# A change to a kernel

A Trainium2 kernel in Tile. Each change is traced through the code before it is run; then its result is given, and at the end why.

## The inputs

From the reference program:

~~~python
D_MODEL = 1024
BATCH = 1
SEQ = 1024
DEPTH = 2
HEAD_DIM = 64
NSA_HEADS = 8
NSA_GROUPS = 2
NSA_HPG = NSA_HEADS // NSA_GROUPS
CMP_BLOCK = 32
CMP_STRIDE = 16
CMP_HIDDEN = 256
SEL_BLOCK = 64
N_SEL = 8
WINDOW = 512
FORCE_BONUS = 1e4
DSA_HEADS = 8
IDX_HEADS = 4
IDX_DIM = 64
DSA_TOPK_MAX = 256
Q_BLOCK = 128
N_BUCKETS = 32
T5_MAX_DIST = 128
N_ATTN_HEADS = NSA_HEADS + DSA_HEADS
LRU_WIDTH = 512
LRU_BLOCKS = 8
LRU_BLOCK_DIM = LRU_WIDTH // LRU_BLOCKS
CONV_WIDTH = 4
LRU_C = 8.0
MLSTM_HEADS = 4
MLSTM_DIM = 128
MLSTM_WIDTH = MLSTM_HEADS * MLSTM_DIM
MLSTM_CHUNK = 64
PLE_DIM = 256
RMS_EPS = 1e-6
NEG = -1e30
N_EVEN = (DEPTH + 1) // 2
N_ODD = DEPTH // 2
NSA_WIDTH = NSA_HEADS * HEAD_DIM
DSA_WIDTH = DSA_HEADS * HEAD_DIM
NSA_KV = NSA_GROUPS * HEAD_DIM
ATTN_SPLITS = (NSA_WIDTH, 6 * NSA_KV, 3 * NSA_HEADS, NSA_WIDTH,
               DSA_WIDTH, HEAD_DIM, HEAD_DIM, IDX_HEADS * IDX_DIM, IDX_DIM, IDX_HEADS, DSA_WIDTH)
ATTN_IN = sum(ATTN_SPLITS)
~~~

The reference program's inputs, by name, type and shape:

~~~text
x: float32 [1, 1024, 1024]
p: float32 [2, 1, 1024, 256]
norm_g: float32 [2, 1024]
final_g: float32 [1024]
ple_w: float32 [2, 256, 1024]
ple_gate_w: float32 [2, 1024, 1024]
t5_table: float32 [32, 16]
attn_w_in: float32 [1, 1024, 3292]
attn_w_out: float32 [1, 1024, 1024]
cmp_pos_k: float32 [1, 32, 64]
cmp_w1_k: float32 [1, 2048, 256]
cmp_w2_k: float32 [1, 256, 64]
cmp_pos_v: float32 [1, 32, 64]
cmp_w1_v: float32 [1, 2048, 256]
cmp_w2_v: float32 [1, 256, 64]
rec_w_in: float32 [1, 1024, 3592]
rec_w_out: float32 [1, 1024, 1024]
lru_conv_w: float32 [1, 4, 512]
lru_conv_b: float32 [1, 512]
lru_wa: float32 [1, 8, 64, 64]
lru_ba: float32 [1, 512]
lru_wx: float32 [1, 8, 64, 64]
lru_bx: float32 [1, 512]
lru_lambda: float32 [1, 512]
mlstm_conv_w: float32 [1, 4, 1024]
mlstm_conv_b: float32 [1, 1024]
mlstm_b_i: float32 [1, 4]
mlstm_b_f: float32 [1, 4]
~~~

## The kernel

This version passes the check below. Parts that the changes do not touch are left out, as marked.

~~~python
import math
from contextlib import ExitStack
import numpy as np
import concourse.bass as bass
import concourse.tile as tile
from concourse import mybir
from concourse._compat import with_exitstack
F32 = mybir.dt.float32
F32R = mybir.dt.float32r
BF = mybir.dt.bfloat16
I32 = mybir.dt.int32
AF = mybir.ActivationFunctionType
OP = mybir.AluOpType
AX = mybir.AxisListType
S = 1024
D = 1024
KT = 8
NT = 8
BIG = 1e30
INF = 3e38
AHEAD, MID = 5, 1
EVAC = 2000
LOAD, PREP = 1, 5
GAP = 6
PRI = 0
LATE_Z = ()
TINY = 1.1754943508222875e-38
EPS = 1e-6
C_ID, C_W, C_CM, C_FORCE, C_ANY, C_TRI, C_LAST, C_MLC, C_END = 0, 128, 512, 640, 768, 769, 897, 1025, 1153
def rd(ap):
    return ap.bitcast(F32)
@with_exitstack
def trunk_kernel(ctx: ExitStack, tc: tile.TileContext, a, out):
    nc = tc.nc
    T, V, A, G = nc.tensor, nc.vector, nc.scalar, nc.gpsimd
    const = ctx.enter_context(tc.tile_pool(name="const", bufs=1))
    wq = nc.gpsimd
    h1 = ctx.enter_context(tc.tile_pool(name="h1", bufs=8))
    dram = ctx.enter_context(tc.tile_pool(name="dram", bufs=1, space=bass.MemoryType.DRAM))
    def wide(pool, shape, dt=F32, name="wide"):
        return pool.tile(list(shape), dt, name=name, tag="wide")
    def tmp(dt=F32, name="tmp", shape=(128, 512)):
        return tmpp.tile(list(shape), dt, name=name, tag="tmp")
    def mm2(name="mm2"):
        return psum.tile([128, 1024], F32, name=name, tag="mm", bufs=2)
    def mm1(name="mm1"):
        return psum.tile([128, 512], F32, name=name, tag="m1", bufs=3)
    def mmn(name):
        return psum.tile([128, 512], F32, name=name, tag="n1", bufs=1)
    scopes = {}
    def enter(name, **kw):
        scopes[name] = ExitStack()
        return scopes[name].enter_context(tc.tile_pool(name=name, reuse_waits="tile", **kw))
    def leave(*names):
        for n in names:
            scopes.pop(n).close()
    l0 = enter("l0", bufs=1)
    psum = enter("ps0", bufs=1, space=bass.MemoryType.PSUM)
    xp = enter("xp", bufs=1)
    rel = enter("rel", bufs=4)
    bigp = enter("big", bufs=7)
    wts, stage = enter("wts", bufs=2), 2
    small = enter("small", bufs=1)
    tmpp = enter("tmp0", bufs=5)
    def big(dt=F32, name="big", shape=(128, 1024)):
        return bigp.tile(list(shape), dt, name=name, tag="big")
    def key(dt=F32R, name="key"):
        return l0.tile([128, 1024], dt, name=name, tag="key", bufs=5)
    cst = const.tile([128, 128], F32, name="cst")
    cst0 = l0.tile([128, C_TRI - C_W], F32, name="cst0")
    ident = cst[:, C_ID:C_ID + 128]
    gn = const.tile([128, 3, KT], F32, name="gn")
    ones = const.tile([128, 1], F32, name="ones")
    V.memset(ones, 1.0)
    zero = const.tile([128, 1], F32, name="zero")
    V.memset(zero, 0.0)
    junkc = const.tile([128, 1], F32, name="junkc")
    lo, hi = slice(0, 64), slice(64, 128)
    def split(h, l, src, eng=V):
        A.activation(h, src, AF.Copy)
        eng.tensor_tensor(l, src, rd(h), op=OP.subtract)
    HALF = (slice(0, 512), slice(512, 1024))
    def square_sum(x, acc):
        sq = tmp(name="sq")
        A.activation(sq, x, AF.Square)
        if acc is None:
            return sq
        V.tensor_tensor(sq, acc, sq, OP.add)
        return sq
    def rstd(acc):
        ps = mmn("ps_ss")
        n = 4
        for t in range(n):
            T.matmul(ps[:, t:t + 1], acc[:, t * 128:(t + 1) * 128], ones, start=True, stop=True)
        v = small.tile([128, 3, n], F32, name="rs", bufs=2)
        V.tensor_scalar(v[:, 0], ps[:, :n], 1.0 / D, EPS, op0=OP.mult, op1=OP.add)
        A.activation(v[:, 1], v[:, 0], AF.Sqrt)
        V.reciprocal(v[:, 1], v[:, 1])
        V.tensor_tensor(v[:, 2], v[:, 1], v[:, 1], OP.mult)
        V.tensor_tensor(v[:, 2], v[:, 2], v[:, 0], OP.mult)
        V.tensor_scalar(v[:, 2], v[:, 2], -0.5, 1.5, op0=OP.mult, op1=OP.add)
        V.tensor_tensor(v[:, 1], v[:, 1], v[:, 2], OP.mult)
        r = mmn("ps_rs")
        for t in range(n):
            T.matmul(r[:, t * 128:(t + 1) * 128], v[:, 1, t:t + 1].to_broadcast([128, 128]), ident,
                     start=True, stop=True)
        return v[:, 1], r
    def halves(pool, name):
        w = [wide(pool, (128, 2, 2, 512), F32R, name) for _ in range(KT // 2)]
        return [(w[k // 2][:, k % 2, 0], w[k // 2][:, k % 2, 1]) for k in range(KT)]
    def scaled(x, g, k, h, l):
        A.activation(h, x, AF.Copy, scale=gn[:, g, k:k + 1])
        V.scalar_tensor_tensor(l, x, gn[:, g, k:k + 1], rd(h), op0=OP.mult, op1=OP.subtract)
    def norms(acc, cols, rows, i):
        c, r = rstd(acc)
        V.tensor_copy(cols[:, i * 4:i * 4 + 4], c)
        A.activation(rows[:, HALF[i]], r, AF.Copy)
    def weights(src, shape, dst=None, space=None):
        a, b = shape
        wh, wl = dst or (wts.tile([128, 1024], F32R, name="wh", tag="wh"),
                         wts.tile([128, 1024], F32R, name="wl", tag="wl"))
        step = max(1, 512 // b)
        for i in range(0, a, step):
            m = min(step, a - i) * b
            w = space or wts.tile([128, 512], F32, name="w", tag="w", bufs=stage)
            wq.dma_start(w[:, :m].rearrange("p (a b) -> p a b", b=b), src[:, i:min(a, i + step)])
            split(wh[:, i * b:i * b + m], wl[:, i * b:i * b + m], w[:, :m], G)
        return [(wh[:, i * b:i * b + b], wl[:, i * b:i * b + b]) for i in range(a)]
    def mm3(ps, wh, wl, xh, xl, first, last):
        T.matmul(ps, wh, xh, start=first, stop=False)
        T.matmul(ps, wh, xl, start=False, stop=False)
        T.matmul(ps, wl, xh, start=False, stop=last)
    def proj(src, X, nk=KT, w=None):
        w = w or weights(src, (nk, 128))
        ps = mm2("ps_proj")
        for c, sl in enumerate(HALF):
            for k in range(nk):
                mm3(ps[:, sl], *w[k], *X[c][k], k == 0, k == nk - 1)
        return ps
    def tokens(X, t, k):
        sl = slice(t % 4 * 128, t % 4 * 128 + 128)
        h, l = X[t // 4][k]
        return h[:, sl], l[:, sl]
    def pair(dt=F32R, n=("kh", "kl")):
        return big(dt, n[0]), big(dt, n[1])
    def times_norm(ps, scale=1.0):
        for sl in HALF:
            t = tmp(name="pn")
            V.scalar_tensor_tensor(t, ps[:, sl], scale, nrow[:, sl], op0=OP.mult, op1=OP.mult)
            yield sl, t
    def stack_q(ps, dst):
        for sl, t in times_norm(ps):
            for e in range(2):
                own, oth = slice(e * 64, e * 64 + 64), slice(64 - e * 64, 128 - e * 64)
                A.activation(dst[e][own, sl], t[own], AF.Copy)
                V.tensor_tensor(dst[e][oth, sl], t[own], rd(dst[e][own, sl]), OP.subtract)
    def stack_k(t, own, kh, kl):
        oth = slice(64 - own.start, 128 - own.start)
        A.activation(kh[own], t[own], AF.Copy)
        A.activation(kh[oth], t[own], AF.Copy)
        V.tensor_tensor(kl[own], t[own], rd(kh[own]), OP.subtract)
        V.tensor_tensor(kl[oth], t[own], rd(kh[own]), OP.subtract)
    def stack_hl(t, own, k):
        oth = slice(64 - own.start, 128 - own.start)
        A.activation(k[own], t[own], AF.Copy)
        V.tensor_tensor(k[oth], t[own], rd(k[own]), OP.subtract)
    nc.gpsimd.dma_start(gn, a["gn"])
    nc.gpsimd.dma_start(cst, a["cst"][:, :C_W])
    nc.gpsimd.dma_start(cst0, a["cst"][:, C_W:C_TRI])
    wbx = xp.tile([128, 4224], F32R, name="wbx", tag="x")
    wb = []
    ncol = const.tile([128, NT], F32, name="ncol")
    nrow = const.tile([128, S], F32, name="nrow")
    A.activation(ncol[:, :1], zero, AF.Sqrt)
    X = [halves(h1, "x0") for _ in range(2)]
    xin, win = [], []
    def load_x(i, k):
        x = key(F32, "x") if len(xin) < 5 else big(name="x")
        xin.append(x.rearrange("p (a b) -> p a b", a=2))
        nc.sync.dma_start(xin[-1], a["x"][k:k + 2, :, HALF[i]].rearrange("k p s -> p k s"))
    def load_wb(w, n):
        w = w[:, :n * 348].rearrange("p (a b) -> p a b", a=n)
        nc.sync.dma_start(w, a["wb"][:, len(win):len(win) + n, :])
        win.extend(w[:, j] for j in range(n))
    load_x(0, 0)
    for j in range(2):
        load_wb(wts.tile([128, 512], F32, name="w", tag="w", bufs=stage), 1)
    load_x(0, 2)
    load_wb(small.tile([128, 1024], F32, name="wb", tag="bt"), 2)
# ... lines 190 to 195 left out
    for i in range(2):
        for k in range(KT):
# ... lines 198 to 201 left out
            scaled(xin[4 * i + k // 2][:, k % 2], 0, k, *X[i][k])
        acc = None
        for k in range(KT):
            acc = square_sum(xin[4 * i + k // 2][:, k % 2], acc)
        norms(acc, ncol, nrow, i)
    tok = l0.tile([128, NT, 348], F32, name="tok")
    gate, wi = tok[:, :, 320:344], tok[:, :, 344:]
    banks = [m[:, sl] for m in (mm2("ps_tok"), mm2("ps_tok")) for sl in HALF] + [mm1("ps_tok") for _ in range(3)]
    for t in range(NT):
        ps = banks[t] if t < 7 else mm2("ps_tok")
        for k in range(KT):
            mm3(ps[:, :348], *tokens(X, t, k), *wb[k], k == 0, k == KT - 1)
        A.activation(tok[:, t], ps[:, :348], AF.Copy, scale=ncol[:, t:t + 1])
    A.activation(gate, gate, AF.Sigmoid)
    A.activation(junkc, gate[:, NT - 1, :1], AF.Exp)
    V.tensor_scalar(wi, wi, 0.0625, None, op0=OP.mult)
# ... lines 218 to 227 left out
    xall = xp.tile([128, 4224], F32, name="xall", tag="x")
    mall = l0.tile([128, 4224], BF, name="mall")
    xs, ms = {}, {}
    POOL = ()
    for t in range(2, NT):
# ... lines 233 to 235 left out
        for h in range(4):
            for c in range(0, n, 512):
# ... lines 238 to 243 left out
                r = rel.tile([128, 512], F32, name="relu", tag="relu")
# ... lines 245 to 250 left out
    sm = small.tile([128, 288], F32, name="sm")
# ... lines 252 to 255 left out
    tb = small.tile([96, 16], F32, name="tb")
    tbb = small.tile([97, 16], BF, name="tbb")
    tbp = small.tile([96, 16], BF, name="tbp")
    ohb = small.tile([97, 2, 383], BF, name="ohb", tag="bt")
# ... lines 260 to 266 left out
    bd = dram.tile([16, 128, 385], F32, name="bd")
    bd1 = dram.tile([16, 384], F32, name="bd1")
# ... lines 269 to 276 left out
    biasc = l0.tile([128, 8, 120], F32, name="biasc")
# ... lines 278 to 284 left out
    qd = dram.tile([4, NT, 64, 2, 4, 128], F32, name="qd")
    zd = dram.tile([8, 128, S], F32, name="zd")
    ks, kw = [key(), key()], [key(), key()]
    def keys_of_groups(t, dst, sl):
        stack_hl(t, lo, dst[0][:, sl])
        stack_hl(t, hi, dst[1][:, sl])
    ACT_T = ((2, 7), (2, 5, 7))
    thr = const.tile([128, 2, 6], F32, name="thr")
# ... lines 293 to 295 left out
    cnt = const.tile([128, 6], F32, name="cnt")
    pre = const.tile([128, 6], I32, name="pre")
    cand = const.tile([128, 6], I32, name="cand")
    ncand = const.tile([128, 6], F32, name="ncand")
    keep = const.tile([128, 6], I32, name="keep")
    junk = xp.tile([128, 1024], BF, name="junk")
    junka = xp.tile([128, 1024], mybir.dt.int8, name="junka")
    def count(x, thresh, op, dst):
        V.tensor_scalar(junk[:, :x.shape[1]], x, thresh, None, op0=op, op1=OP.add, accum_out=dst)
    xu = {}
    for t in range(2, NT):
        if t not in ACT_T[0]:
            n = 128 * (t + 1)
            if t == 6 or t == 7 and 6 not in xu:
                xu67 = big(BF, "xu", (128, 2048))
            xu[t] = xu67[:, (t - 6) * 1024:(t - 6) * 1024 + n] if t > 5 else (
                xu[4].tensor if 0 else rel.tile([128, 1024], BF, name="xu", tag="relu")[:, :n])
# ... lines 313 to 316 left out
    for bit in range(30, -1, -1):
# ... lines 318 to 327 left out
    kth = const.tile([128, 6], F32, name="kth")
    V.tensor_scalar(ncand, pre.bitcast(F32), -1.0, None, op0=OP.mult)
    V.tensor_tensor(kth, pre.bitcast(F32), ncand, OP.max)
    V.tensor_scalar(kth, kth, TINY, None, op0=OP.is_ge)
    V.tensor_tensor(kth, kth, pre.bitcast(F32), OP.mult)
    for t in range(2, NT):
        j = slice(t - 2, t - 1)
        n = 128 * (t + 1)
        w = small.tile([128, 1024], F32, name="tk", tag="bt")
# ... lines 337 to 346 left out
    def store_q(c, q2, t0, n):
        for i in range(2):
            for e in range(2):
                nc.sync.dma_start(qd[c // 2, t0:t0 + n, :, i, (c % 2) * 2 + e, :].rearrange("t d q -> d t q"),
                                  rd(q2[i][e * 64:e * 64 + 64, :n * 128]).rearrange("d (t q) -> d t q", t=n))
# ... lines 352 to 358 left out
    def half_proj(ps, c, i, out):
        w = weights(a["wa"][c], (KT, 128))
        for k in range(KT):
            mm3(ps, *w[k], *X[i][k], k == 0, k == KT - 1)
        V.tensor_tensor(out, ps, nrow[:, HALF[i]], OP.mult)
    def z_store(c, sl, t, g, eng=V):
        A.activation(g, t, AF.Tanh, scale=0.5)
        eng.scalar_tensor_tensor(t, g, 1.0, t, op0=OP.add, op1=OP.mult)
        nc.sync.dma_start(zd[c, :, sl], t)
    def z_gate(c):
        if c in LATE_Z:
            ps, t = mm1("ps_z"), tmp(name="zp")
            half_proj(ps, 15 + c, 0, t)
            z_store(c, HALF[0], t, tmp(name="zg"))
        else:
            ps = proj(a["wa"][15 + c], X)
            with tc.high_priority(offset=EVAC):
                for sl, t in times_norm(ps):
                    z_store(c, sl, t, tmp(name="zg"))
# ... lines 378 to 380 left out
    def blocks_of(w, ps):
        src = []
        for g in range(2):
            own = slice(g * 64, g * 64 + 64)
            k2 = big(name="kc2")
            V.tensor_tensor(k2[lo], ps[own], nrow[own], OP.mult)
            A.activation(k2[hi, :1023], k2[lo, 1:], AF.Copy)
            src.append(k2)
# ... lines 389 to 398 left out
    kcs = l0.tile([128, 128], F32R, name="kcs")
    vc2 = l0.tile([128, 2, 128], F32, name="vc2")
# ... lines 401 to 430 left out
    def first_keys(c, dst):
        ps, t = mm1("ps_kw"), small.tile([128, 512], F32, name="kwp", tag="bt")
        half_proj(ps, c, 0, t)
        keys_of_groups(t, dst, HALF[0])
# ... lines 435 to 444 left out
    def pieces(src, space=None):
        w = []
        for i in (0, 4):
            v = wts.tile([128, 2, 512], F32R, name="wf", tag="wf", bufs=2)
            w += weights(src[:, i:i + 4], (4, 128), (v[:, 0], v[:, 1]), space if i else None)
        return w
    psum = enter("ps1", bufs=1, space=bass.MemoryType.PSUM)
    wm = cst0[:, :384]
    def scores(t, g, h, q, keys, k0, far, near, scale, vi):
        n = 128 * (t + 1) - k0
        nf = max(0, 128 * (t - 1) - k0)
        L = small.tile([128, 1024], F32, name="L", bufs=6)
        st = small.tile([128, 4], F32, name="st", bufs=8)
# ... lines 458 to 460 left out
        for c, m in zip(cut, np.diff(cut).tolist()):
            s = psum.tile([128, 512], F32, name="ps_s", tag="s", bufs=3)
            for i in range(2):
                T.matmul(s[:, :m], q[:, i, h, :], keys[:, k0 + c:k0 + c + m], start=i == 0, stop=i == 1)
            for x, y in ((c, min(nf, c + m)), (max(nf, c), c + m)):
# ... lines 466 to 469 left out
                else:
                    pen, view = near[:, x - nf:y - nf], lambda v: v
                V.tensor_tensor_reduce(view(L[:, x:y]), view(s[:, x - c:y - c]), pen, 1.0, prev, OP.add, OP.min,
                                       st[:, k:k + 1])
                prev = st[:, k:k + 1]
                k = 1 - k
        A.activation(L[:, :n], L[:, :n], AF.Exp, bias=prev, scale=-1.0, accum_out=st[:, 2:3])
        V.reciprocal(st[:, 3:4], st[:, 2:3])
        if scale is None:
            V.tensor_scalar(L[:, :n], L[:, :n], st[:, 3:4], None, op0=OP.mult)
# ... lines 480 to 482 left out
    def transposed(L, t, k0):
        nk = t + 1 - k0 // 128
        ps = []
        for b in range(0, nk, 4):
            m = min(4, nk - b)
            pt = psum.tile([128, 512], F32, name="ps_pt", tag="pt", bufs=3)
            for i in range(m):
                T.transpose(pt[:, i * 128:(i + 1) * 128], L[:, (b + i) * 128:(b + i + 1) * 128], ident)
            p = small.tile([128, 512], F32, name="pt", bufs=4)
            A.activation(p[:, :m * 128], pt[:, :m * 128], AF.Copy)
            ps += [p[:, i * 128:(i + 1) * 128] for i in range(m)]
        return ps
    def weighted(ps, O, d, last):
        h, k0, vi = d["h"], d["k0"], d["vi"]
        rows = slice((h % 2) * 64, (h % 2) * 64 + 64)
        c = h // 2 + (2 if vi == 4 else 0)
        cols = slice(c * 128, c * 128 + 128)
        for i, p in enumerate(ps):
            T.matmul(O[rows, cols], tok[:, k0 // 128 + i, vi * 64:vi * 64 + 64], p, start=False, stop=last and i == len(ps) - 1,
                     skip_group_check=True)
    def compressed(g, t, q):
        s = psum.tile([128, 512], F32, name="ps_c", tag="c", bufs=1)
# ... lines 505 to 508 left out
        pc = small.tile([128, 4, 64], F32, name="pc")
        st = small.tile([128, 4, 4], F32, name="stc")
        bc = lambda x: x.unsqueeze(2).to_broadcast([128, 4, 64])
        V.tensor_tensor(pc, s[:, :256].rearrange("p (h c) -> p h c", h=4),
                        biasc[:, g * 4:g * 4 + 4, 56 - 8 * t:120 - 8 * t], OP.add)
        V.tensor_reduce(st[:, 0], pc, AX.X, OP.min)
        G.tensor_tensor(pc, pc, bc(st[:, 0]), op=OP.subtract)
        A.activation(pc, pc, AF.Exp, scale=-1.0)
        if t >= 4:
            V.scalar_tensor_tensor(pc, pc, TINY, pc, op0=OP.is_ge, op1=OP.mult)
        V.tensor_reduce(st[:, 1], pc, AX.X, OP.add)
        V.reciprocal(st[:, 2], st[:, 1])
        share = gate[:, t].rearrange("p (h b) -> p h b", b=3)[:, g * 4:g * 4 + 4, 0]
        if t == 0:
# ... lines 523 to 527 left out
        else:
            V.tensor_tensor(pc, pc, bc(st[:, 2]), OP.mult)
            V.scalar_tensor_tensor(pc, pc, TINY, pc, op0=OP.is_ge, op1=OP.mult)
            w = small.tile([128, 160], F32, name="imp")
# ... lines 532 to 541 left out
        pt = psum.tile([128, 512], F32, name="ps_ct", tag="c", bufs=1)
        for i in range(2):
            T.transpose(pt[:, i * 128:(i + 1) * 128], pc[:, 2 * i:2 * i + 2].rearrange("p h c -> p (h c)"), ident)
        p = small.tile([128, 256], F32, name="pct", bufs=1)
# ... lines 546 to 550 left out
    def load(p, t):
        u = Block()
        u.t, u.p, u.q = t, p, {}
        for g in (p, 2 + p):
            u.q[g] = small.tile([128, 2, 4, 128], F32R, name="q", bufs=4)
            for e in range(2):
                nc.sync.dma_start(rd(u.q[g][e * 64:e * 64 + 64]), qd[g, t])
            if g not in bias:
                bias[g] = small.tile([128, 4, 256], F32, name="bias", bufs=4)
                nc.sync.dma_start(bias[g], bass.AP(tensor=bd.tensor, offset=bd.offset + g * 4 * 128 * 385 + 127,
                                                     ap=[[384, 128], [128 * 385, 4], [1, 256]]))
        u.z = small.tile([128, 4, 128], F32, name="z")
# ... lines 563 to 565 left out
    def prepare(u):
# ... lines 567 to 569 left out
        nn = n - nf
        blocks = lambda x: x.rearrange("p (b c) -> p b c", c=64)
        same = lambda v: v
        u.cmp, sel = compressed(g, t, u.q[g])
        k0 = max(0, t - 4) * 128
        w0 = 0 if t >= 4 else 128
        win, chosen, dsa = [], [], []
        for h in range(4):
            mul = lambda b: gate[:, t, (g * 4 + h) * 3 + b:(g * 4 + h) * 3 + b + 1]
            near = bias[g][:, h, 256 - nn:]
            win.append(dict(g=g, h=h, keys=kw[g], k0=k0, near=near, scale=mul(2), vi=2 + g,
                            far=lambda x, y: (wm[:, w0 + x:w0 + y], same)))
            def sel_mask(near=near):
                nm = small.tile([128, 256], F32, name="nm", bufs=3)
                G.tensor_tensor(blocks(nm[:]), blocks(near),
                                sel[:, nf // 64:n // 64].unsqueeze(2).to_broadcast([128, 4, 64]), op=OP.add)
                return nm
            if sel is None:
                more = dict(near=near, far=lambda x, y: (zero.to_broadcast([128, y - x]), same))
            else:
                more = dict(near=sel_mask, far=lambda x, y: (
                    sel[:, x // 64:y // 64].unsqueeze(2).to_broadcast([128, (y - x) // 64, 64]), blocks))
            chosen.append(dict(g=g, h=h, keys=ks[g], k0=0, scale=mul(1), vi=g, **more))
            near = bias[2 + g][:, h, 256 - nn:]
            def top_mask(near=near):
                nm = small.tile([128, 256], F32, name="nm", bufs=3)
                G.tensor_tensor(nm, near, ms[t][:, nf:n], op=OP.add)
                return nm
            dsa.append(dict(g=2 + g, h=h, keys=kb, k0=0, near=top_mask if t >= 2 else near, scale=None, vi=4,
                            far=lambda x, y: (ms[t][:, x:y], same)))
        u.heads = [x for wd in zip(win, dsa) for x in wd] + chosen
        for d in u.heads:
            d["t"], d["q"] = t, u.q[d["g"]]
    def begin(u):
        u.O = psum.tile([128, 512], F32, name="ps_o", tag="o", bufs=1)
        T.matmul(u.O[:, :256], vc2[:, u.p], u.cmp, start=True, stop=False, skip_group_check=True)
    Y = [{}, {}]
    def finish(u):
        c, p = u.t // 4, u.p
        sl = slice(u.t % 4 * 128, u.t % 4 * 128 + 128)
        y = small.tile([128, 4, 128], F32, name="y")
        V.scalar_tensor_tensor(y, u.O.rearrange("p (a b) -> p a b", a=4), 0.5, u.z, op0=OP.mult, op1=OP.mult)
        for i, k in enumerate((2 * p, 4 + 2 * p)):
            if k not in Y[c]:
                Y[c][k] = wide(h1, (128, 2, 2, 512), F32R, "y")
            h, l = Y[c][k][:, :, 0, sl], Y[c][k][:, :, 1, sl]
            A.activation(h, y[:, 2 * i:2 * i + 2], AF.Copy)
            G.tensor_tensor(l, y[:, 2 * i:2 * i + 2], rd(h), op=OP.subtract)
    def attention():
        fw = pieces(a["wa"][6], small.tile([128, 512], F32, name="fill", bufs=1))
# ... lines 620 to 625 left out
        def projections():
            w = fw
            todo = [(kw, 6, 1), (ks, 5, 1)] + [(None, 15 + c, 1) for c in LATE_Z]
            for n, (kind, c, i) in enumerate(todo):
                ps = psum.tile([128, 512], F32, name="ps_fill", tag="pt", bufs=3)
                t = small.tile([128, 512], F32, name="fill", bufs=1)
                for k in range(KT):
                    mm3(ps, *w[k], *X[i][k], k == 0, k == KT - 1)
                    if k < KT - 1:
                        yield
                V.tensor_tensor(t, ps, nrow[:, HALF[i]], OP.mult)
                if kind is None:
                    z_store(c - 15, HALF[i], t, ps, V)
# ... lines 639 to 648 left out
        def mask(j):
            if j < len(units):
                i, k = units[j]
                d = blocks[i].heads[k]
                if callable(d["near"]):
                    d["near"] = d["near"]()
# ... lines 655 to 660 left out
                i, k = units[j]
                mask(j + 2)
                pend[j] = scores(**blocks[i].heads[k])
                if k == LOAD and i + 1 < len(order):
                    blocks.append(load(*order[i + 1]))
                if k == PREP and i + 1 < len(order):
                    prepare(blocks[i + 1])
            b = j - AHEAD + MID
            if 0 <= b < len(units):
                i, k = units[b]
                d = blocks[i].heads[k]
                pend[b] = transposed(pend[b], d["t"], d["k0"])
            c = j - AHEAD
            if 0 <= c:
                i, k = units[c]
                u = blocks[i]
                d = u.heads[k]
                if k == 0:
                    begin(u)
                weighted(pend.pop(c), u.O, d, k == 11)
                if k == 11:
                    finish(u)
        return nonlocal_w[0]
    wq = nc.sync
    first = attention()
    leave("ps1", "att", "l0")
    h2 = ctx.enter_context(tc.tile_pool(name="h2", bufs=8, reuse_waits="tile"))
    Y = [[(Y[c][k // 2 * 2][:, k % 2, 0], Y[c][k // 2 * 2][:, k % 2, 1]) for k in range(KT)] for c in range(2)]
    def sub_layer_end(l, Y, xin, consume, first=None):
        x1 = [halves(h2, "x1") for c in range(2)]
        for c in range(KT):
            ps = proj(a["wo"][l, c], Y, w=first if c == 0 else None)
            for i, sl in enumerate(HALF):
                xr = tmp(name="xr")
                nc.sync.dma_start(xr, xin[c][:, sl])
                V.tensor_tensor(xr, ps[:, sl], xr, OP.add)
                split(*x1[i][c], xr)
        pe = ple.tile([128, 2, 2, 2, 512], F32R, name="pe")
        P = [[(pe[:, c, k, 0], pe[:, c, k, 1]) for k in range(2)] for c in range(2)]
        for k in range(2):
            for c, sl in enumerate(HALF):
                w = tmp(name="p")
                nc.sync.dma_start(w, a["p"][l, k, :, sl])
                split(*P[c][k], w)
        xo = [wide(h1, (128, 2, S), F32, "xo") for _ in range(KT // 2)]
        xo = [xo[c // 2][:, c % 2] for c in range(KT)]
        accs = [None, None]
        def gated(c, i, ps, pp):
            sl = HALF[i]
            x = xo[c][:, sl]
            A.activation(x, ps, AF.Sigmoid)
            V.tensor_tensor(x, pp, x, OP.mult)
            V.tensor_tensor(x, x, rd(x1[i][c][0]), OP.add)
            V.tensor_tensor(x, x, rd(x1[i][c][1]), OP.add)
            accs[i] = square_sum(x, accs[i])
        def embed(pp, w, i):
            for k in range(2):
                mm3(pp, *w[k], *P[i][k], k == 0, k == 1)
        def gate_sum(ps, w, i):
            for k in range(KT):
                mm3(ps, *w[k], *x1[i][k], k == 0, k == KT - 1)
        def embed_weights(c):
            v = ple.tile([128, 2, 256], F32R, name="wple", bufs=2)
            return weights(a["plew"][l, c], (2, 128), (v[:, 0], v[:, 1]))
        held = {}
        def hold(c):
            dst = None
            if c < 6:
                v = wide(h1, (128, 2, 1024), F32R, "wg")
                dst = v[:, 0], v[:, 1]
            v = ple.tile([128, 2, 256], F32R, name="wheld", bufs=4)
            held[c] = weights(a["plew"][l, c], (2, 128), (v[:, 0], v[:, 1])), weights(a["gatew"][l, c], (KT, 128), dst)
        def both_weights(c):
            return embed_weights(c), weights(a["gatew"][l, c], (KT, 128))
        ahead = [both_weights(0)]
        for c in range(4):
            if c < 3:
                ahead.append(both_weights(c + 1))
            if c < 2:
                hold(4 + c)
            we, wg = ahead[c]
            ps = mm2("ps_gate")
            for i, sl in enumerate(HALF):
                pp = mm1("ps_ple")
                embed(pp, we, i)
                gate_sum(ps[:, sl], wg, i)
                gated(c, i, ps[:, sl], pp)
        hold(6)
        hold(7)
        for i in range(2):
            for c in ((4, 5, 6, 7), (6, 7, 4, 5))[i]:
                if c not in held:
                    hold(c)
                t = mm2("ps_gate")
                gate_sum(t[:, :512], held[c][1], i)
                embed(t[:, 512:], held[c][0], i)
                gated(c, i, t[:, :512], t[:, 512:])
            consume(i, xo, accs[i])
    xd = dram.tile([KT, 128, S], F32, name="xd")
    X = []
    def next_layer(i, x, acc):
        X.append(halves(h2, "x1n"))
        for c in range(KT):
            nc.sync.dma_start(xd[c, :, HALF[i]], x[c][:, HALF[i]])
            scaled(x[c][:, HALF[i]], 1, c, *X[i][c])
        norms(acc, ncol, nrow, i)
    wts, stage = enter("wts", bufs=2), 2
    psum = enter("ps2", bufs=1, space=bass.MemoryType.PSUM)
    tmpp = enter("tmp1", bufs=6)
    ple = enter("ple", bufs=1)
    small = enter("small", bufs=2)
    sub_layer_end(0, Y, a["x"], next_layer, first)
    leave("small", "ple", "tmp1", "wfirst")
    l1 = enter("l1", bufs=1)
    tmpp = enter("tmp2", bufs=4)
    small = enter("small", bufs=2)
    vx = l1.tile([128, NT, 4, 129], F32, name="vx")
    G.memset(vx[:, :, :, 128:], 1.0)
    lif = l1.tile([128, NT, 8], F32, name="lif")
    rb = [[], []]
    for grp, k, m in ((0, 0, 3), (0, 3, 3), (0, 6, 2), (1, 0, 4), (1, 4, 4)):
        dst = None
        if grp or k < 6:
            v = wide(h1, (128, 2, 1024), F32R, "rb")
            dst = v[:, 0], v[:, 1]
        rb[grp] += weights(a["rb"][:, k:k + m, 256 * (1 - grp):520 - 264 * grp], (m, 264 - 8 * grp), dst)
    for half in range(2):
        for grp in range(2):
            n = 264 - 8 * grp
            for t in range(half * 4, half * 4 + 4):
                ps = mm1("ps_v")
                for k in range(KT):
                    mm3(ps[:, :n], *tokens(X, t, k), *rb[grp][k], k == 0, k == KT - 1)
                A.activation(vx[:, t, 2 - 2 * grp:4 - 2 * grp, :128], ps[:, :256].rearrange("p (h e) -> p h e", h=2),
                             AF.Copy, scale=ncol[:, t:t + 1])
                if grp == 0:
                    V.tensor_scalar(lif[:, t], ps[:, 256:264], ncol[:, t:t + 1], None, op0=OP.mult)
    cst1 = l1.tile([128, C_END - C_TRI], F32, name="cst1")
    nc.sync.dma_start(cst1, a["cst"][:, C_TRI:])
    vec = l1.tile([128, 3, 4], F32, name="vec")
    nc.sync.dma_start(vec, a["vecs"])
    cw = l1.tile([128, 12, 5], F32, name="cw")
    nc.sync.dma_start(cw[:, :4], a["convc"])
    nc.sync.dma_start(cw[:, 4:], a["convd"])
    bif = l1.tile([128, 8], F32, name="bif")
    nc.sync.dma_start(bif, bass.AP(tensor=a["bif"].tensor, offset=a["bif"].offset, ap=[[0, 128], [1, 8]]))
    def softplus_of_minus(f, w):
        V.tensor_scalar(w[:, 0], f, -1.0, None, op0=OP.mult)
        V.tensor_tensor(w[:, 1], w[:, 0], f, OP.min)
        A.activation(w[:, 1], w[:, 1], AF.Exp)
        V.tensor_scalar(w[:, 2], w[:, 1], 1.0, None, op0=OP.add)
        A.activation(w[:, 3], w[:, 2], AF.Ln)
        V.tensor_scalar(w[:, 2], w[:, 2], -1.0, None, op0=OP.add)
        V.tensor_scalar(w[:, 4], w[:, 2], 0.0, None, op0=OP.is_equal)
        V.tensor_tensor(w[:, 2], w[:, 2], w[:, 4], OP.add)
        V.tensor_tensor(w[:, 3], w[:, 3], w[:, 4], OP.add)
        V.reciprocal(w[:, 2], w[:, 2])
        V.tensor_tensor(w[:, 3], w[:, 3], w[:, 1], OP.mult)
        V.tensor_tensor(w[:, 3], w[:, 3], w[:, 2], OP.mult)
        V.scalar_tensor_tensor(w[:, 0], w[:, 0], 0.0, w[:, 3], op0=OP.max, op1=OP.add)
        return w[:, 0]
    QK = 0.25 * 128 ** -0.5
    N32 = NT * 4
    lf = l1.tile([128, NT, 4], F32, name="lf")
    li = l1.tile([128, NT, 4], F32, name="li")
    bcast = lambda x: x.unsqueeze(1).to_broadcast([128, NT, 4])
    V.tensor_tensor(li, lif[:, :, :4], bcast(bif[:, :4]), OP.add)
    V.tensor_tensor(lf, lif[:, :, 4:], bcast(bif[:, 4:]), OP.add)
    flat = lambda x: x.rearrange("p a b -> p (a b)")
    sp = softplus_of_minus(flat(lf), tmp(name="spf", shape=(128, 5, N32)))
    V.tensor_scalar(flat(lf), sp, -1.0, None, op0=OP.mult)
    pr = [mm2("ps_lf"), mm2("ps_li")]
    for t in range(NT):
        T.transpose(pr[0][:4, t * 128:(t + 1) * 128], lf[:, t], ident)
        T.transpose(pr[1][:4, t * 128:(t + 1) * 128], li[:, t], ident)
    row = []
    for sl in HALF:
        row.append(tmp(name="row"))
        A.activation(row[-1][:4], pr[0][:4, sl], AF.Copy)
        V.tensor_tensor_scan(row[-1][:4], row[-1][:4], pr[1][:4, sl], row[0][:4, 511:] if len(row) > 1 else 0.0,
                             op0=OP.add, op1=OP.max)
    bm = l1.tile([128, 2, N32], F32, name="bm")
    ps = mm1("ps_bm")
    T.matmul(ps[:, :N32], cst1[:, C_TRI - C_TRI:C_TRI - C_TRI + 128], flat(lf), start=True, stop=True)
    V.tensor_copy(bm[:, 0], ps[:, :N32])
    ps = mm1("ps_m")
    for t in range(NT):
        T.transpose(ps[:, t * 4:t * 4 + 4], row[t // 4][:4, t % 4 * 128:t % 4 * 128 + 128], ident[:4, :4])
    V.tensor_copy(bm[:, 1], ps[:, :N32])
    ps = mm1("ps_last")
    T.matmul(ps[:, :2 * N32], cst1[:, C_LAST - C_TRI:C_LAST - C_TRI + 128], flat(bm), start=True, stop=True)
    lastv = l1.tile([128, 2, N32], F32, name="lastv")
    V.tensor_copy(flat(lastv), ps[:, :2 * N32])
    b_, m_, bl_, ml_ = bm[:, 0], bm[:, 1], lastv[:, 0], lastv[:, 1]
    gt = l1.tile([128, 6, N32], F32, name="gt")
    PREV, U, AS, WK, KEEP, EMN = range(6)
    mp = l1.tile([128, N32], F32, name="mp")
# ... lines 858 to 870 left out
    def rec(dt=F32, name="rec"):
        return rgp.tile([128, 512], dt, name=name, tag="rec", bufs=4)
    def conv(ps, c, half, x):
        w = tmp(name="cin", shape=(128, 515))
        if half:
            V.tensor_tensor(w, ps[:, 509:], nrow[:, 509:], OP.mult)
        else:
            V.memset(w[:, :3], 0.0)
            V.tensor_tensor(w[:, 3:], ps[:, :512], nrow[:, :512], OP.mult)
        A.activation(x, w[:, 3:], AF.Identity, bias=cw[:, c, 4:5], scale=cw[:, c, 3:4])
        for i in range(3):
            V.scalar_tensor_tensor(x, w[:, i:i + 512], cw[:, c, i:i + 1], x, op0=OP.mult, op1=OP.add)
        return x
    s8 = softplus_of_minus(vec[:, 2], l1.tile([128, 5, 4], F32, name="spl"))
    V.tensor_scalar(s8, s8, -8.0, None, op0=OP.mult)
    V.tensor_scalar(vec[:, 1], vec[:, 1], 0.5, None, op0=OP.mult)
    v = rgp.tile([128, 2, 1024], F32R, name="gws")
# ... lines 888 to 893 left out
    for c in range(4):
# ... lines 895 to 909 left out
        A.activation(ig, r, AF.Tanh, scale=s8[:, c:c + 1])
        A.activation(r, r, AF.Exp, scale=s8[:, c:c + 1])
        A.activation(h, r, AF.Square)
        V.scalar_tensor_tensor(h, h, 1.0, ig, op0=OP.add, op1=OP.mult)
        A.activation(h, h, AF.Sqrt, scale=-0.25)
        V.tensor_tensor(x, x, h, OP.mult)
        V.tensor_tensor_scan(h, r, x, 0.0, op0=OP.mult, op1=OP.add)
# ... lines 917 to 925 left out
    C = l1.tile([128, 4, 129], F32, name="C")
    ht = [wide(h1, (128, 2, S), F32, "ht") for _ in range(2)]
    ht = [ht[c // 2][:, c % 2] for c in range(4)]
    for t in range(NT):
        sl = slice(t * 128, (t + 1) * 128)
        col = lambda k, h: gt[:, k, t * 4 + h:t * 4 + h + 1]
        h4 = lambda x: x.rearrange("p (h e) -> p h e", h=4)
        pu = mm1("ps_u")
        for h in range(4):
            T.matmul(pu[:, h * 128:(h + 1) * 128], col(U, h).to_broadcast([128, 128]), ident, start=True, stop=True)
        e = small.tile([128, 512], F32, name="e", tag="e")
        V.tensor_tensor(h4(e[:]), h4(pu[:]), cst1[:, C_MLC - C_TRI:C_MLC - C_TRI + 128].unsqueeze(1).to_broadcast([128, 4, 128]), OP.add)
        for h in range(4):
            A.activation(e[:, h * 128:(h + 1) * 128], e[:, h * 128:(h + 1) * 128], AF.Exp, bias=col(AS, h))
        pS = mm1("ps_S")
        for h in range(4):
            T.matmul(pS[:, h * 128:(h + 1) * 128], qk[4 + h][:, sl], qk[h][:, sl], start=True, stop=True)
        V.scalar_tensor_tensor(e, pS, QK, e, op0=OP.mult, op1=OP.mult)
        num = small.tile([128, 4, 129], F32, name="num")
        for p in range(2):
            if t:
                pi = mm1("ps_i")
                for h in (2 * p, 2 * p + 1):
                    o = pi[:, (h % 2) * 256:(h % 2) * 256 + 129]
                    T.matmul(o, qk[h][:, sl], C[:, h], start=True, stop=True)
                    A.activation(num[:, h], o, AF.Copy, scale=col(PREV, h))
            pn = mm1("ps_n")
            for h in (2 * p, 2 * p + 1):
                T.matmul(pn[:, (h % 2) * 256:(h % 2) * 256 + 129], e[:, h * 128:(h + 1) * 128], vx[:, t, h],
                         start=True, stop=True)
            pnv = pn.rearrange("p (h e) -> p h e", h=2)[:, :, :129]
            nv = num[:, 2 * p:2 * p + 2]
            if t:
                V.tensor_tensor(nv, pnv, nv, OP.add)
            else:
                V.tensor_copy(nv, pnv)
        d = small.tile([128, 2, 4], F32, name="den")
        den = num[:, :, 128]
        V.tensor_scalar(d[:, 0], den, -1.0, None, op0=OP.mult)
        V.tensor_tensor(d[:, 0], d[:, 0], den, OP.max)
        V.tensor_tensor(d[:, 0], d[:, 0], gt[:, EMN, t * 4:t * 4 + 4], OP.max)
        V.reciprocal(d[:, 1], d[:, 0])
        V.tensor_tensor(num[:, :, :128], num[:, :, :128], d[:, 1].unsqueeze(2).to_broadcast([128, 4, 128]), OP.mult)
        pt = mm1("ps_ht")
        for h in range(4):
            T.transpose(pt[:, h * 128:(h + 1) * 128], num[:, h, :128], ident)
            A.activation(ht[h][:, sl], pt[:, h * 128:(h + 1) * 128], AF.Copy)
        if t < NT - 1:
            pk = mm1("ps_k")
            for h in range(4):
                T.transpose(pk[:, h * 128:(h + 1) * 128], qk[4 + h][:, sl], ident)
            kw_ = small.tile([128, 512], F32, name="kw", tag="e")
            V.tensor_tensor(h4(kw_[:]), h4(pk[:]), gt[:, WK, t * 4:t * 4 + 4].unsqueeze(2).to_broadcast([128, 4, 128]), OP.mult)
            for p in range(2):
                pc = mm1("ps_C")
                for h in (2 * p, 2 * p + 1):
                    o = pc[:, (h % 2) * 256:(h % 2) * 256 + 129]
                    T.matmul(o, kw_[:, h * 128:(h + 1) * 128], vx[:, t, h], start=True, stop=True)
                    if t:
                        V.scalar_tensor_tensor(C[:, h], C[:, h], col(KEEP, h), o, op0=OP.mult, op1=OP.add)
                    else:
                        V.tensor_copy(C[:, h], o)
    leave("rg")
    tmpp = enter("tmpo", bufs=8)
    Y = [[], []]
    for p in range(4):
        y = hs if p < 2 else ht
        for half in range(2):
            w = wide(h1 if p < 3 else h2, (128, 2, 2, 512), F32R, "y1")
            Y[half] += [(w[:, i, 0], w[:, i, 1]) for i in range(2)]
        for c in (2 * (p % 2), 2 * (p % 2) + 1):
            if p >= 2:
                ps = proj(a["ra"][16 + c], X)
                for sl, g in times_norm(ps):
                    A.activation(g, g, AF.Tanh, scale=0.5)
                    V.scalar_tensor_tensor(y[c][:, sl], g, 1.0, y[c][:, sl], op0=OP.add, op1=OP.mult)
            ps = proj(a["ra"][12 + 8 * (p // 2) + c], X)
            with tc.high_priority(offset=PRI):
                for half, (sl, t) in enumerate(times_norm(ps)):
                    g = tmp(name="zg")
                    A.activation(g, t, AF.Tanh, scale=0.5)
                    V.scalar_tensor_tensor(g, g, 1.0, t, op0=OP.add, op1=OP.mult)
                    V.scalar_tensor_tensor(g, y[c][:, sl], 0.25 if p >= 2 else 0.5, g, op0=OP.mult, op1=OP.mult)
                    split(*Y[half][4 * (p // 2) + c], g)
    leave("tmpo", "small", "tmp2", "l1")
    def finish_all(i, x, acc):
        _, r = rstd(acc)
        for c in range(KT):
            o = x[c][:, HALF[i]]
            V.scalar_tensor_tensor(o, o, gn[:, 2, c:c + 1], r, op0=OP.mult, op1=OP.mult)
            nc.sync.dma_start(out[c][:, HALF[i]], o)
    tmpp = enter("tmp3", bufs=6)
    ple = enter("ple", bufs=1)
    small = enter("small", bufs=2)
    sub_layer_end(1, Y, xd, finish_all)
    leave("small", "ple", "tmp3", "ps2", "wts")
_NAMES = ["x", "p", "gn", "cst", "oh", "sm", "t5", "wa", "wb", "w1", "wo", "plew", "gatew",
          "ra", "rb", "convc", "convd", "gates", "vecs"]
def _constants():
    c = np.zeros((128, C_END), np.float32)
    r = np.arange(128)[:, None]
    j = np.arange(128)[None, :]
    c[:, C_ID:C_ID + 128] = r == j
    c[:, C_W:C_W + 128] = np.where(j > r, 0.0, BIG)
    c[:, C_CM:C_CM + 128] = np.where(j > r, -BIG, 0.0)
    t = np.arange(S).reshape(8, 128).T[:, :, None]
    nb = np.arange(16)[None, None, :]
    cur = t // 64
    forced = (nb == 0) | (nb == cur) | (nb == cur - 1)
    c[:, C_FORCE:C_FORCE + 128] = np.where(nb * 64 <= t, 1e4 * forced, -BIG).reshape(128, 128)
    c[:, C_ANY] = np.arange(128) >= 31
    c[:, C_TRI:C_TRI + 128] = r <= j
    c[:, C_LAST:C_LAST + 128] = r == 127
    c[:, C_MLC:C_MLC + 128] = np.where(r <= j, 0.0, -BIG)
    dist = np.arange(-127, 256)
    n = np.maximum(dist, 0)
    nf = np.maximum(n, 1).astype(np.float32)
    large = 16 + (np.log(nf / np.float32(16)) / np.float32(math.log(128 / 16)) * np.float32(16)).astype(np.int32)
    bucket = np.where(n < 16, n, np.minimum(large, 31))
    oh = np.zeros((97, 383), np.float32)
    for i, d in enumerate(dist):
        oh[[96] if d < 0 else [bucket[i], 32 + bucket[i], 64 + bucket[i]], i] = 1.0
    return c, np.stack([oh, oh[:, ::-1]], 1)
def _layout(i):
    o = {}
    tiles = lambda w: w.reshape(-1, 128, w.shape[-1])
    chunks = lambda w: np.ascontiguousarray(
        w.reshape(w.shape[0] // 128, 128, w.shape[1] // 128, 128).transpose(2, 1, 0, 3))
    vec = lambda v: v.reshape(-1, 128).T
    o["x"] = tiles(i["x"][0].T)
    o["p"] = np.stack([i["p"][l, 0].T.reshape(2, 128, S) for l in range(2)])
    o["gn"] = np.stack([vec(i["norm_g"][0]), vec(i["norm_g"][1]), vec(i["final_g"])], 1)
    o["cst"], o["oh"] = _constants()
    w = i["attn_w_in"][0]
    cols = lambda s, n: w[:, s:s + n]
    o["wa"] = chunks(np.concatenate([cols(2456, 256), cols(2712, 64), cols(2328, 64), cols(512, 256), cols(768, 128),
                                     cols(1024, 128), cols(0, 512), cols(1816, 512), cols(1304, 512),
                                     cols(2780, 512)], 1))
    wb = np.concatenate([cols(896, 128), cols(1152, 128), cols(2392, 64), cols(1280, 24), cols(2776, 4)], 1)
    o["wb"] = tiles(wb).transpose(1, 0, 2)
    o["w1"] = np.stack([i["cmp_w1_k"][0], i["cmp_w1_v"][0]]).reshape(2, 16, 128, 256).transpose(0, 2, 1, 3)
    sm = np.zeros((128, 288), np.float32)
    sm[:, :32] = np.stack([i["cmp_pos_k"][0], i["cmp_pos_v"][0]]).reshape(2, 16, 128).transpose(2, 0, 1).reshape(128, 32)
    sm[:, 32:] = np.stack([i["cmp_w2_k"][0], i["cmp_w2_v"][0]]).reshape(2, 2, 128, 64).transpose(2, 0, 1, 3).reshape(128, 256)
    o["sm"] = sm
    o["t5"] = np.concatenate([np.tile(i["t5_table"], (3, 1)), np.tile(i["t5_table"][31], (96, 1))], 1)
    o["wo"] = np.stack([chunks(i["attn_w_out"][0]), chunks(i["rec_w_out"][0])])
    o["plew"] = np.stack([chunks(i["ple_w"][l]) for l in range(2)])
    o["gatew"] = np.stack([chunks(i["ple_gate_w"][l]) for l in range(2)])
    w = i["rec_w_in"][0]
    o["ra"] = chunks(np.concatenate([cols(0, 512), cols(1024, 1024), cols(512, 512), cols(2568, 1024)], 1))
    o["rb"] = tiles(cols(2048, 520)).transpose(1, 0, 2)
    o["convc"] = np.concatenate([i["lru_conv_w"][0], i["lru_conv_b"]], 0).reshape(5, 4, 128).transpose(2, 1, 0)
    o["convd"] = np.concatenate([i["mlstm_conv_w"][0], i["mlstm_conv_b"]], 0).reshape(5, 8, 128).transpose(2, 1, 0)
    gw = np.stack([i["lru_wa"][0], i["lru_wx"][0]])
    bd = np.zeros((2, 4, 2, 64, 2, 64), np.float32)
    for q in range(2):
        bd[:, :, q, :, q, :] = gw.reshape(2, 4, 2, 64, 64)[:, :, q]
    o["gates"] = bd.reshape(2, 4, 128, 128).transpose(2, 0, 1, 3)
    o["vecs"] = np.stack([vec(i["lru_ba"][0]), vec(i["lru_bx"][0]), vec(i["lru_lambda"][0])], 1)
    o["bif"] = np.concatenate([i["mlstm_b_i"][0], i["mlstm_b_f"][0]])[None]
    return {k: np.ascontiguousarray(v, np.float32) for k, v in o.items()}
def kernel(**inputs):
    import concourse.bacc as bacc
    from concourse.bass_utils import run_bass_kernel_spmd
    nc = bacc.Bacc("TRN2", target_bir_lowering=False, num_devices=1)
    arrays, aps = {}, {}
    for name, arr in _layout({k: np.asarray(v) for k, v in inputs.items()}).items():
        arrays[f"in_{name}_dram"] = arr
        aps[name] = nc.dram_tensor(f"in_{name}_dram", arr.shape, mybir.dt.from_np(arr.dtype), kind="ExternalInput").ap()
    out = nc.dram_tensor("out_0_dram", (KT, 128, S), F32, kind="ExternalOutput").ap()
    with tile.TileContext(nc) as tc:
        trunk_kernel(tc, aps, out)
# ... lines 1099 to 1102 left out
~~~

## The check

Each version is built for the chip and then run in the instruction-level simulator with its race detector on. The run must end, and the outputs must be finite and agree with the reference within bounds. A version can fail by a data race, a semaphore race, a deadlock, NaN or inf, wrong values, a read of memory that it has not written, or a refusal by the build. The simulator fills memory that was never written with NaN and refuses most reads of bytes that still belong to an earlier tile. Tile gives a tile its slot at its first write; tiles of one tag take their slots in the order in which the code first writes them, while other ready work may be reordered; a deadlock over slots is found when the kernel is built.

## Change 1, to the kernel above

~~~diff
--- before.py
+++ after.py
@@ -22,6 +22,7 @@
 EVAC = 2000
 LOAD, PREP = 1, 5
 GAP = 6
+HOLD = {1: 4, 2: 5}
 PRI = 0
 LATE_Z = ()
 TINY = 1.1754943508222875e-38
@@ -94,8 +95,7 @@
             T.matmul(ps[:, t:t + 1], acc[:, t * 128:(t + 1) * 128], ones, start=True, stop=True)
         v = small.tile([128, 3, n], F32, name="rs", bufs=2)
         V.tensor_scalar(v[:, 0], ps[:, :n], 1.0 / D, EPS, op0=OP.mult, op1=OP.add)
-        A.activation(v[:, 1], v[:, 0], AF.Sqrt)
-        V.reciprocal(v[:, 1], v[:, 1])
+        G.tensor_scalar(v[:, 1], v[:, 0], -0.5, None, op0=OP.pow)
         V.tensor_tensor(v[:, 2], v[:, 1], v[:, 1], OP.mult)
         V.tensor_tensor(v[:, 2], v[:, 2], v[:, 0], OP.mult)
         V.tensor_scalar(v[:, 2], v[:, 2], -0.5, 1.5, op0=OP.mult, op1=OP.add)
@@ -736,8 +736,8 @@
         for c in range(4):
             if c < 3:
                 ahead.append(both_weights(c + 1))
-            if c < 2:
-                hold(4 + c)
+            if c in HOLD:
+                hold(HOLD[c])
             we, wg = ahead[c]
             ps = mm2("ps_gate")
             for i, sl in enumerate(HALF):
@@ -745,17 +745,21 @@
                 embed(pp, we, i)
                 gate_sum(ps[:, sl], wg, i)
                 gated(c, i, ps[:, sl], pp)
-        hold(6)
-        hold(7)
+        for c in range(4, 8):
+            if c not in held:
+                hold(c)
+        rest = None
         for i in range(2):
             for c in ((4, 5, 6, 7), (6, 7, 4, 5))[i]:
-                if c not in held:
-                    hold(c)
                 t = mm2("ps_gate")
                 gate_sum(t[:, :512], held[c][1], i)
                 embed(t[:, 512:], held[c][0], i)
                 gated(c, i, t[:, :512], t[:, 512:])
-            consume(i, xo, accs[i])
+                if rest:
+                    rest()
+                    rest = None
+            rest = consume(i, xo, accs[i])
+        return rest
     xd = dram.tile([KT, 128, S], F32, name="xd")
     X = []
     def next_layer(i, x, acc):
@@ -763,13 +767,13 @@
         for c in range(KT):
             nc.sync.dma_start(xd[c, :, HALF[i]], x[c][:, HALF[i]])
             scaled(x[c][:, HALF[i]], 1, c, *X[i][c])
-        norms(acc, ncol, nrow, i)
+        return lambda: norms(acc, ncol, nrow, i)
     wts, stage = enter("wts", bufs=2), 2
     psum = enter("ps2", bufs=1, space=bass.MemoryType.PSUM)
     tmpp = enter("tmp1", bufs=6)
     ple = enter("ple", bufs=1)
     small = enter("small", bufs=2)
-    sub_layer_end(0, Y, a["x"], next_layer, first)
+    sub_layer_end(0, Y, a["x"], next_layer, first)()
     leave("small", "ple", "tmp1", "wfirst")
     l1 = enter("l1", bufs=1)
     tmpp = enter("tmp2", bufs=4)
@@ -1009,6 +1013,8 @@
                     split(*Y[half][4 * (p // 2) + c], g)
     leave("tmpo", "small", "tmp2", "l1")
     def finish_all(i, x, acc):
+        return lambda: finish_half(i, x, acc)
+    def finish_half(i, x, acc):
         _, r = rstd(acc)
         for c in range(KT):
             o = x[c][:, HALF[i]]
@@ -1017,7 +1023,7 @@
     tmpp = enter("tmp3", bufs=6)
     ple = enter("ple", bufs=1)
     small = enter("small", bufs=2)
-    sub_layer_end(1, Y, xd, finish_all)
+    sub_layer_end(1, Y, xd, finish_all)()
     leave("small", "ple", "tmp3", "ps2", "wts")
 _NAMES = ["x", "p", "gn", "cst", "oh", "sm", "t5", "wa", "wb", "w1", "wo", "plew", "gatew",
           "ra", "rb", "convc", "convd", "gates", "vecs"]
~~~

### Trace

1. Hunks in order.
   - `HOLD = {1: 4, 2: 5}` is a new constant.
   - `rstd`: ScalarE Sqrt plus VectorE reciprocal become one `G.tensor_scalar(v[:, 1], v[:, 0], -0.5, None, op0=OP.pow)`. It touches the `small` tile `rs` (bufs=2).
   - Gate loop: `hold(4)` moves from c=0 to c=1 and `hold(5)` from c=1 to c=2. This affects h1 tag `wide`, ple `wheld` (4), `wple` (2) and wts `w`, `wh`, `wl` (2 each).
   - After the loop: `hold(6)`, `hold(7)` become a loop over 4..7. `consume` now returns a closure `rest`, run after the first `gated` of the next half. The last one is returned.
   - `next_layer` returns `lambda: norms(...)`, and the caller adds `()`.
   - `finish_all` returns a lambda on the new `finish_half`, and the caller adds `()`.

2. Operands of the new GpSimd instruction. `v` is `small.tile([128, 3, n], F32)` in SBUF. `v[:, 0]` and `v[:, 1]` are [128, 4] fp32, contiguous. The Trainium skill's PSUM page forbids GpSimd any PSUM operand. The PSUM read `ps[:, :n]` stays on VectorE, in `V.tensor_scalar(v[:, 0], ps[:, :n], 1.0 / D, EPS, ...)`, so the rule is kept. Whether GpSimd accepts `pow` is not stated by the Trainium skill. The immediate form with `None` as second operand follows other `tensor_scalar` calls in the file. This remains a small build risk.

3. Value of the new instruction. Before, `v1 = 1/sqrt(v0)`; now `v1 = v0 ** -0.5`, the same quantity. `v0` is mean square plus 1e-6, so the base is positive and no NaN follows. The next lines compute v1², times v0, then 1.5 − 0.5·that, then multiply into v1. This Newton step squares away a moderate relative error. The bytes of `v[:, 1]` are first written by GpSimd and then read by VectorE; both are tile accesses, so Tile orders them with a semaphore. The result feeds the broadcast matmuls as before.

4. Does removing Sqrt strand anything? `A.activation(ncol[:, :1], zero, AF.Sqrt)` still runs before `norms` writes `ncol`. It only writes a zero that is overwritten by `V.tensor_copy(cols[:, i * 4:i * 4 + 4], c)` for i=0. No later line depends on the Sqrt table being present, since the skill's ScalarE page says a back-end pass places a load before each activation that needs one.

5. Are all four weights present before use? Trips:
   - c=0: not in HOLD.
   - c=1: `hold(4)`.
   - c=2: `hold(5)`.
   - c=3: none.

   Then `for c in range(4, 8): if c not in held` runs hold(6) and hold(7). So `held` has 4, 5, 6, 7 before `held[c][1]` is read. `wheld` is allocated four times with bufs=4, so no reuse is needed.

6. Slots of `wh`/`wl`, two each. Writes in order:
   - gate weights 0 take slot A and 1 take slot B;
   - 2 waits for gate 0, and 3 waits for gate 1;
   - holds 4 and 5 pass `dst` and take no `wh`;
   - hold 6 waits for gate 2, and hold 7 for gate 3.

   At c=1 the code order is weights 2, hold(4), gate 1. Weights 2 needs only gate 0, already earlier in code. At c=2, weights 3 needs gate 1, also earlier. Weights 6 and 7 come after gate 3. No writer waits on a matmul that comes after it. Staging `w` is freed by the split of the same load, so it follows the same order.

7. Slots of h1 `wide`, 8 in all. The first-write order is now:
   - xo0 (in gated(0,0));
   - hold 4 (c=1);
   - hold 5 (c=2), xo1 (gated(2,0));
   - xo2 (c=4), xo3 (c=6).

   Six tiles are live together. The earlier tenants are Y tiles: 8 in layer 0, 6 in layer 1. They are last read by `proj` in the first loop of `sub_layer_end`, before any of these writes. All six can be placed without freeing one another. In layer 1, the `rb` tiles are written after both halves. Slots of the held weights come free after the i=1 gate_sum, and nothing there waits for `rb`.

8. Lifetime of the deferred `acc`. Square sums use `tmp` with bufs=6. Numbering them:
   - 1..8 come from c=0..3, both halves;
   - 9..12 are half 0 for c=4..7, where 12 is `accs[0]`;
   - 13 is gated(6,1), which adds onto 8.

   When 13 is made, the live tiles are 12, 8 and 13. Six slots cover that. `rest()` then emits `T.matmul(ps[:, t:t + 1], acc[...])` reading 12. Tiles 14, 15 and 16 follow and need slots already freed: with a ring, 18 would be the first to reuse 12's slot, and none is made. Could the closure see the wrong `acc`? `next_layer(i, x, acc)` binds its own parameters per call, so the rebinding of `accs[1]` does not alter it.

9. Control of `rest`. During i=0 it is None, so nothing is called. After the half, `rest = consume(0, ...)`. At i=1, c=6, after gated, `rest()` runs norms(0) and is cleared. Trips c=7, 4, 5 skip it. `consume(1, ...)` returns the second closure, which is returned and called by the trailing `()`. Each runs exactly once, before `leave("small", "ple", "tmp1", "wfirst")` or the layer-1 `leave`. So `small`, `psum` and `tmpp` still name open pools.

10. PSUM in the new position. ps2 holds mm 2×2 banks, m1 3 and n1 1, making 8, unchanged. In `rstd`, `ps_ss` then `ps_rs` share n1's one slot. `ps_ss` is last read by the `v[:, 0]` line, before `ps_rs` is written. `ps_rs` is read by norms' copy or by the eight `finish_half` ops, and the next `ps_ss` waits for those. None of those readers needs a later n1 tile. GpSimd `pow` sits between the two uses and waits only on VectorE.

11. GpSimd neighbours. Before the pow come the splits of hold(6) and hold(7), which wait on gates 2 and 3; after it, later weight splits. The pow of half 0 waits for tile 12, then the matmuls, then v0. TensorE work before it includes gate_sum(6,1), which needs the hold(6) weights, split earlier on GpSimd. No cycle forms.

12. Deferred writes against readers. norms(0) writes `ncol[:, 0:4]` and `nrow[:, :512]`; no line of the i=1 loop reads either. The first readers are the layer-1 `vx` activation and `conv`, after the second closure. In layer 1, `finish_half(0)` scales `x[c][:, HALF[0]]` in place. Gated(·,1) touches `xo[c][:, HALF[1]]` only, so half 0 is already final. `gn` is constant.

13. Slots of h2. X[0] tiles are still written inside `next_layer(0)`, after the last half-0 read of x1[0] in gated(7,0). Only `norms` moved, and it uses no h2 tile, so the four freed slots suffice as code order shows.

14. Forecast. The riskiest new access is the late read of `accs[0]` after gated(6,1); it closes with `tmpp = enter("tmp1", bufs=6)` and the count in step 8. The remaining doubt is GpSimd's acceptance of `pow`. A pass is expected.

Verdict before the run: it passes the check (chance of passing: 88 in 100).

### Result

The version was refused by the build.

~~~text
AssertionError: tensor_scalar on nc.gpsimd: op0=pow and op1=bypass must each be one of bypass, add, subtract, mult, max, min, is_equal, is_gt, is_ge, is_le, is_lt, the Pool engine's TENSOR_SCALAR op set (neuron-cc: NCC_IXCG966 "Instruction engine check failed (Pool)"; a bit-vector op pair is a Vector-engine-only form there, NCC_IBIR766). not_equal and the bit-vector ops run on nc.vector.tensor_scalar; divide, pow, mod and abs_max on neither engine's tensor_scalar
  line 1104, in kernel: trunk_kernel(tc, aps, out)
  line 206, in trunk_kernel: norms(acc, ncol, nrow, i)
  line 115, in norms: c, r = rstd(acc)
  line 98, in rstd: G.tensor_scalar(v[:, 1], v[:, 0], -0.5, None, op0=OP.pow)
~~~

## Trying a fix

The message refuses op0=pow with op1=bypass on nc.gpsimd.tensor_scalar: pow is outside the Pool engine's TENSOR_SCALAR set, and the message adds that neither engine's tensor_scalar has it. The call is the change's new line in `rstd`, `G.tensor_scalar(v[:, 1], v[:, 0], -0.5, None, op0=OP.pow)`. It is reached from the first `norms(acc, ncol, nrow, i)` of the kernel, so the build stopped before the reordered gate loop. Steps 2 and 14 left this as an open doubt; step 2 called it a small build risk. A repair has to supply 1/sqrt(v0) in `v[:, 1]` with legal instructions. Moving pow to VectorE would meet the same refusal, so the former Sqrt activation and `V.reciprocal` return on this line alone. All norms share `rstd`, and no other printed line uses pow. `HOLD`, the holds and the deferred closures stay.

~~~diff
--- before.py
+++ after.py
@@ -96,5 +96,6 @@
         v = small.tile([128, 3, n], F32, name="rs", bufs=2)
         V.tensor_scalar(v[:, 0], ps[:, :n], 1.0 / D, EPS, op0=OP.mult, op1=OP.add)
-        G.tensor_scalar(v[:, 1], v[:, 0], -0.5, None, op0=OP.pow)
+        A.activation(v[:, 1], v[:, 0], AF.Sqrt)
+        V.reciprocal(v[:, 1], v[:, 1])
         V.tensor_tensor(v[:, 2], v[:, 1], v[:, 1], OP.mult)
         V.tensor_tensor(v[:, 2], v[:, 2], v[:, 0], OP.mult)
~~~

Both restored instructions passed in the kernel before the change, and the Newton lines after them are untouched, so the refusal and any doubt about accuracy go. No tile or slot is added. The remaining risk is the reordered part, not yet reached: six `wide` tiles against eight slots, four `wheld` slots, and the late read of `accs[0]`, with one further `tmp` tile before `rest()` and three after it against six slots. These counts close, so a pass is likely. Chance of passing: 92 in 100.

The patched version passed the check.

The run confirms that `rstd` builds with Sqrt and reciprocal, and that the change's other hunks, run together, end with correct outputs in the simulator; no chip ran the patched version. The patch cures the fault for the check. It gives up the change's move of the inverse square root from ScalarE and VectorE to GpSimd; `HOLD`, the moved holds and the deferred closures stay, though no run tested any of them alone.

## Why change 1 failed

An instruction builds only if the engine it is issued on has its ALU operation for that instruction. The rule and the op set come from the build's message. Before the change `rstd` met it with an activation function on ScalarE and VectorE's own `reciprocal`, so no `tensor_scalar` had to raise to a power.

On a chip. The build refuses this version, so no program exists and nothing reaches a chip.

The trace in hindsight. Step 2 is where the trace went wrong. It leaned on "The immediate form with `None` as second operand follows other `tensor_scalar` calls in the file". That supports the form of the arguments, not the operation or the engine.

In the printed code every other `tensor_scalar` is issued on `V`, with mult, add, is_ge, is_equal or an operation passed in as `op`, and no other line uses `OP.pow`. The printed compute calls on `G` are `memset` and `tensor_tensor`. In the printed code operation and engine were both without precedent, which deserved far more weight than "a small build risk" and a forecast of 88. Step 3 then worked out the value of an instruction not shown to exist, and step 11 scheduled it.

The patched version keeps the holds and the deferred closures, and its run raised nothing against steps 5 to 9 on weights, slots and closures.

To carry over. When a change moves arithmetic to another engine or brings in an ALU operation the kernel never used, check that engine's op set for that exact instruction before its value or ordering; for `tensor_scalar`, the message rules out `pow` on both GpSimd and VectorE.
